# A change to a kernel

A Trainium2 kernel in raw Bass. Each change is traced through the code before it is run; then its result is given, and at the end why.

## The inputs

From the reference program:

~~~python
D_MODEL = 1024
BATCH = 1
SEQ = 256
DEPTH = 2
DEC_BATCH = 8
DEC_SEQ = 4
PAST_LEN = 256
PAGE_SIZE = 128
N_HEADS = 8
HEAD_DIM = D_MODEL // N_HEADS
IDX_HEADS = 8
IDX_DIM = 64
IDX_TOPK = 256
IDX_QBLOCK = 64
ATTN_SCALE = HEAD_DIM ** -0.5
ATTN_SPLITS = (N_HEADS * HEAD_DIM,
               2 * N_HEADS * HEAD_DIM,
               3 * N_HEADS * HEAD_DIM,
               3 * N_HEADS * HEAD_DIM + IDX_HEADS * IDX_DIM,
               3 * N_HEADS * HEAD_DIM + IDX_HEADS * IDX_DIM + IDX_DIM)
ATTN_IN = 3 * N_HEADS * HEAD_DIM + IDX_HEADS * IDX_DIM + IDX_DIM + IDX_HEADS
GM_CHUNK = 128
GM_WIDTH = D_MODEL
GM_GROUPS = 8
GM_GROUP_DIM = GM_WIDTH // GM_GROUPS
D_FF = 2816
N_EXPERTS = 8
TOP_K_EXPERTS = 2
D_FF_EXPERT = 3584
N_ATTN_LAYERS = (DEPTH + 1) // 2
N_GMLP_LAYERS = DEPTH // 2
EPS = 1e-6
NEG = -1e30
kernel_name = 'dsa_gmlp_hybrid_step'
~~~

The reference program's inputs, by name, type and shape:

~~~text
x_prompt: float32 [1, 256, 1024]
x_sample: float32 [8, 4, 1024]
cache_k: float32 [1, 20, 128, 8, 128]
cache_v: float32 [1, 20, 128, 8, 128]
cache_kidx: float32 [1, 20, 128, 64]
page_table: int32 [8, 2]
norm_mix: float32 [2, 1024]
norm_ffn: float32 [2, 1024]
attn_w_in: float32 [1, 1024, 3656]
attn_g_q: float32 [1, 128]
attn_g_k: float32 [1, 128]
attn_g_kidx: float32 [1, 64]
attn_w_out: float32 [1, 1024, 1024]
gm_w_in: float32 [1, 1024, 2048]
gm_ln_g: float32 [1, 1024]
gm_ln_b: float32 [1, 1024]
gm_w_s: float32 [1, 8, 128, 128]
gm_b_s: float32 [1, 8, 128]
gm_w_out: float32 [1, 1024, 1024]
ffn_w_gate: float32 [1, 1024, 2816]
ffn_w_up: float32 [1, 1024, 2816]
ffn_w_down: float32 [1, 2816, 1024]
moe_w_router: float32 [1, 1024, 8]
moe_w_gate: float32 [1, 8, 1024, 3584]
moe_w_up: float32 [1, 8, 1024, 3584]
moe_w_down: float32 [1, 8, 3584, 1024]
~~~

## The kernel

This version passes the check below. Parts that the changes do not touch are left out, as marked.

~~~python
import itertools
from contextlib import ExitStack
import concourse.bass as bass
from concourse import mybir
from concourse.alu_op_type import AluOpType as ALU
F32 = mybir.dt.float32
F32R = mybir.dt.float32r
I32 = mybir.dt.int32
ACT = mybir.ActivationFunctionType
AX = mybir.AxisListType
P = 128
D = 1024
KD = D // P
NP = 256
NSEQ, TS = 8, 4
NS = NSEQ * TS
T = NP + NS
ROWS = [P, P, NS]
H, HD = 8, 128
# ... lines 20 to 26 left out
E = 8
CH = 512
NCH = DFE // CH
# ... lines 30 to 39 left out
QU = 4
WRING = 4
NV = 5
WD = 3
# ... lines 44 to 55 left out
class Bank:
# ... lines 57 to 59 left out
    def add(self, name, consumer):
        self.index[name] = len(self.order)
        self.order.append(consumer)
    def ap(self, name):
        return self.banks[self.index[name] % len(self.banks)]
    def full(self, name):
        return self.full_sem, self.index[name] + 1
    def freed(self, name):
        n = self.index[name]
        who = self.order[n]
        return self.freed_sem[who], self.order[:n + 1].count(who)
    def free_sem(self, name):
        return self.freed_sem[self.order[self.index[name]]]
    def room(self, engine, name):
        n = self.index[name] - len(self.banks)
        if n >= 0:
            who = self.order[n]
            engine.wait_ge(self.freed_sem[who], self.order[:n + 1].count(who))
def build(nc, a, out):
    ctx = ExitStack()
    def sem(name):
        return ctx.enter_context(nc.semaphore(name))
    def sb(name, shape, dt=F32, stack=None):
        return (stack or ctx).enter_context(nc.sbuf_tensor(name, shape, dt))
    def both(name, shape, stack=None):
        with ExitStack() as under:
            bits12 = sb(name + "_r", shape, F32R, stack=under)
        return sb(name, shape, stack=stack), bits12
# ... lines 88 to 95 left out
    assert IH * T + NSEQ * NS + T + 2 * WS + 2 * NS * IH <= SLOT
# ... lines 97 to 99 left out
    ones = sb("ones", [P, P])
    upper = sb("upper", [P, P])
    iota = sb("iota", [P, P])
    epst = sb("epst", [P, 1])
    trunk = ExitStack()
    xT = sb("xT", [P, KD, T], stack=trunk)
    hT, hT_r = both("hT", [P, KD, T], trunk)
    bmask = sb("bmask", [NS, NSEQ], stack=trunk)
# ... lines 108 to 113 stand in the diff
    under.close()
    tok = sb("tok", [P, 3, D], stack=early)
    vmask3 = sb("vmask3", [NS, TS, NSEQ], stack=early)
    vmask = sb("vmask", [NS, TS], stack=early)
    selm = sb("selm", [P, 2, NS], stack=early)
# ... lines 119 to 161 left out
    pt_i = sb("pt_i", [1, NSEQ * PAGES], I32, stack=early)
    pair_sel = sb("pair_sel", [P, H, 2 * TS], stack=early)
    kipT = sb("kipT", [P, NSEQ * PAGES, P], stack=early)
    kip = sb("kip", [P, NSEQ * PAGES, 2, ID], stack=early)
    early.close()
    dense = ExitStack()
    wd = sb("wd", [P, WD, 1024], F32R, stack=dense)
    hL, hL_r = both("hL", [P, KD, T], dense)
    ffn = ExitStack()
# ... lines 171 to 176 stand in the diff
    gu = sb("gu", [P, KD, T], stack=gm)
    lng = sb("lng", [P, D], stack=gm)
    lnb = sb("lnb", [P, D], stack=gm)
    wsr = sb("wsr", [P, 8, P], stack=gm)
    wsT = sb("wsT", [P, 8, P], stack=gm)
    wsS = sb("wsS", [NS, 8, NS], stack=gm)
    wst4 = sb("wst4", [NS, 8, TS], stack=gm)
    bsb = sb("bsb", [P, 8, P], stack=gm)
    bn = sb("bn", [P, 3, 12], stack=gm)
    mv = sb("mv", [P, 3, 4], stack=gm)
    gm.close()
    dense.close()
    trunk.close()
# ... lines 190 to 229 left out
    a_full, a_act, a_dve = sem("a_full"), sem("a_act"), sem("a_dve")
    b_full, b_act, b_dve = sem("b_full"), sem("b_act"), sem("b_dve")
    A = Bank(banks[0:6], a_full, {"act": a_act, "dve": a_dve})
    B = Bank(banks[6:8], b_full, {"act": b_act, "dve": b_dve})
    w_in = [sem(f"w_in{i}") for i in range(RING)]
    x_in = [sem(f"x_in{i}") for i in range(3)]
    par_in, pt_in, kip_in, gm_in, wr_in, ws_in = (sem(n) for n in
        ("par_in", "pt_in", "kip_in", "gm_in", "wr_in", "ws_in"))
    const, zeros, chain, achain, pchain = (sem(n) for n in ("const", "zeros", "chain", "achain", "pchain"))
    sq_act, sq_dve, root, h_ready = (sem(n) for n in ("sq_act", "sq_dve", "root", "h_ready"))
    par_ok, kisq_ok, kiroot, kiT_ok, kip2_ok, kieps_ok = (sem(n) for n in ("par_ok", "kisq_ok", "kiroot", "kiT_ok", "kip2_ok", "kieps_ok"))
    hg_ready = sem("hg_ready")
    score_ok, masked, smask_ok, selw_ok = (sem(n) for n in ("score_ok", "masked", "smask_ok", "selw_ok"))
    qsq, qroot, qk_ok = (sem(n) for n in ("qsq", "qroot", "qk_ok"))
    neg_ok, exp_ok, p_ok = (sem(n) for n in ("neg_ok", "exp_ok", "p_ok"))
    kt_free, part_used = sem("kt_free"), sem("part_used")
    v_head, v_tail, v_used, o_used = (sem(n) for n in ("v_head", "v_tail", "v_used", "o_used"))
    pair_ok, stat_zero, stat_head = (sem(n) for n in ("pair_ok", "stat_zero", "stat_head"))
    stored = sem("stored")
    ln_ok, lnroot, ws_ok, wsS_ok = (sem(n) for n in ("ln_ok", "lnroot", "ws_ok", "wsS_ok"))
    mk_ok, mix_ok, ln_bad = (sem(n) for n in ("mk_ok", "mix_ok", "ln_bad"))
    moe_zero, neg_m1, ex_ok, sel_ok, items_ok = (sem(n) for n in ("moe_zero", "neg_m1", "ex_ok", "sel_ok", "items_ok"))
# ... lines 252 to 257 stand in the diff
    ro_full, xgr_ok = sem("ro_full"), sem("xgr_ok")
    heTh_ok, xgh_ok, hoh_ok, yh_ok = (sem(n) for n in ("heTh_ok", "xgh_ok", "hoh_ok", "yh_ok"))
    sg_ok, he_ok, heT_ok, xg_ok, pickT_ok, y_ok, pick_ok, sc_ok = (sem(n) for n in
        ("sg_ok", "he_ok", "heT_ok", "xg_ok", "pickT_ok", "y_ok", "pick_ok", "sc_ok"))
    SCORES = {3 + g: g for g in range(6)}
# ... lines 263 to 268 left out
    B.add(("ssq", 0), "act")
# ... lines 270 to 290 left out
    for half in range(2):
# ... lines 292 to 294 left out
        for half in range(2):
# ... lines 296 to 318 left out
    for i in range(NSEQ // 2):
        A.add(("ov", i, 0), "act")
        A.add(("ov", i, 1), "dve")
    B.add("so", "act")
    for m in range(KD):
# ... lines 324 to 330 stand in the diff
    B.add(("ssq", 2), "act")
    for half in range(2):
        for m in range(3):
            A.add(("gv", m, half), "act")
# ... lines 335 to 341 stand in the diff
        A.add(("mix", g), "dve")
    for m in range(KD):
        A.add(("go", m), "dve")
        if m == 4:
            for t in range(3):
                A.add(("xo", t, 0), "act")
    B.add("rtT", "dve")
    B.add("rt", "dve")
# ... lines 350 to 352 left out
        for half in range(2):
# ... lines 354 to 374 left out
        last = min(4 * i + 3, NFB - 1)
        stream += [(("fg", i), A.full(("fg", last))), (("fu", i), A.full(("fu", last)))]
    for half in range(2):
# ... lines 378 to 385 left out
    for n, (name, _) in enumerate(stream):
# ... lines 387 to 393 left out
    for half in range(2):
        quarters += [(("v", half), "rows", q) for q in range(QU)]
    F0 = len(quarters)
    for f in range(NFB):
        quarters += [(("fg", f // 4), "cols", f % 4), (("fu", f // 4), "cols", f % 4)]
    for half in range(2):
        for part in range(3):
            quarters += [(("fd", half, part), "rows", q) for q in range(min(8, NFB - 8 * part) // 2)]
    for half in range(2):
# ... lines 403 to 405 left out
    first_of = {}
    for n, (tile, _, _) in enumerate(quarters):
        first_of.setdefault(tile, n)
    VQ0 = first_of["v", 0]
    FD0, GV0, GU0, GO0 = (first_of[t] for t in (("fd", 0, 0), ("gv", 0), ("gu", 0), ("go", 0)))
# ... lines 411 to 414 left out
        width = min(CH, DFF - CH * tile[1]) if tile[0] in ("fg", "fu") else CH
# ... lines 416 to 425 left out
    def of_pair(g, pg, e, part, bank=None):
# ... lines 427 to 478 left out
    def _(sp):
# ... lines 480 to 483 left out
        for n, (name, _) in enumerate(stream):
# ... lines 485 to 520 left out
            elif name[0] == "fd":
                _, half, part = name
# ... lines 523 to 531 left out
        def expert_tile(e, g, kind, c):
# ... lines 533 to 537 left out
            else:
                chunks = a["moe_w_down"][0].rearrange("e (c f) d -> (e c) f d", c=NCH)
# ... lines 540 to 559 left out
    def _(pool):
        done = [0]
        def link(ins):
            done[0] += 1
            ins.then_inc(pchain, 1)
            pool.wait_ge(pchain, done[0])
# ... lines 566 to 624 left out
        last = nc.gpsimd.memset(htok[2 * NS:P, 4, :].bitcast(F32), 0.0)
        last.then_inc(moe_zero, 1)
    @block.scalar
    def _(act):
        nonlocal N_STORED
        done = [0]
        def link(ins):
            done[0] += 1
            ins.then_inc(achain, 1)
            act.wait_ge(achain, done[0])
        def copy(dst, src):
            return nc.scalar.activation(dst, src, ACT.Copy)
        def store(dst, src):
            nonlocal N_STORED
            N_STORED += 1
            act.dma_start(dst, src).then_inc(stored, 16)
        split = [0]
        def heads_before(stop):
            while split[0] < stop:
                n = split[0]
                act.wait_ge(*arrived_at[quarters[n][0]])
                ahead, first = (WRING, 0) if n < F0 else (WD, F0)
                if n >= first + ahead:
                    act.wait_ge(d_used, n - ahead + 1)
                copy(its_heads(n), in_tile(n)).then_inc(d_head, 1)
                split[0] += 1
        def h_heads(ready, seen, src=hL):
            for c in range(KD):
                act.wait_ge(ready, seen + c + 1)
                copy(hT_r[:, c, :], src[:, c, :]).then_inc(h_head, 1)
        start_counters(act, pickT_ok)
        act.dma_start(xin[:, 0, :], x_prompt[0:P, :]).then_inc(x_in[0], 16)
        for r, w in enumerate((a["norm_mix"][0], a["norm_ffn"][0], a["norm_mix"][1], a["norm_ffn"][1])):
            act.dma_start(small[8 * r:8 * r + 8, :], w.rearrange("(c p) -> c p", p=P)).then_inc(par_in, 16)
        act.dma_start(small[32:33, :], a["attn_g_q"]).then_inc(par_in, 16)
# ... lines 660 to 671 stand in the diff
        nc.scalar.activation(hT[:, 4:8, :], xT[:, 4:8, :], ACT.Square).then_inc(sq_act, 1)
        act.wait_ge(zeros, 1)
        def take_qi(p):
            act.wait_ge(*A.full(("qi", p)))
            bank = A.ap(("qi", p))
# ... lines 677 to 680 left out
            last.then_inc(a_act, 1)
        take_qi(0)
        act.wait_ge(*B.full(("ssq", 0)))
        nc.scalar.activation(rt[:], B.ap(("ssq", 0))[:, 0:T], ACT.Sqrt, bias=epst[:, 0:1], scale=1.0 / D)\
          .then_inc(b_act, 1)
        take_qi(2)
        act.wait_ge(sq_dve, 1)
# ... lines 688 to 690 left out
        nc.scalar.activation(kisq[:], A.ap("ki")[:, 0:T], ACT.Square).then_inc(kisq_ok, 1)
        act.wait_ge(*B.full("kissq"))
        nc.scalar.activation(rt[:], B.ap("kissq")[:, 0:T], ACT.Sqrt, scale=1.0 / P).then_inc(b_act, 1)
        heads_before(3)
        for q in range(4):
            act.wait_ge(*A.full(("kipt", q)))
            copy(kipT[:, 4 * q:4 * q + 4, :], A.ap(("kipt", q))[:].rearrange("p (a s) -> p a s", a=4)).then_inc(a_act, 1)
        def take_indexer(n):
            if n == 0:
# ... lines 700 to 702 left out
                copy(kitok[0:NS, 2, :], kio[0:NS, 2, 0:ID]).then_inc(a_act, 1)
                for g in range(2):
                    act.wait_ge(*A.full(("iss", g)))
                    nc.scalar.activation(rls[:, g, :], A.ap(("iss", g))[:, 0:WS], ACT.Relu, scale=ID ** -0.5)\
                      .then_inc(a_act, 1)
            elif n in SCORES:
                g = SCORES[n]
                act.wait_ge(h_tail, KD)
                act.wait_ge(*A.full(("is", g)))
                nc.scalar.activation(rl[:, g, :], A.ap(("is", g))[:], ACT.Relu, scale=ID ** -0.5).then_inc(a_act, 1)
        for n in range(17):
            if n < 16:
# ... lines 715 to 717 left out
                nc.scalar.activation(sq2[:, n % 2, :], A.ap(("qk", n))[:, 0:T], ACT.Square).then_inc(qsq, 1)
                heads_before(n + 1 + WRING)
            if n >= 1:
# ... lines 721 to 724 left out
                nc.scalar.activation(rt2[:, j % 2, :], B.ap(("qkn", j))[:, 0:T], ACT.Sqrt, bias=epst[:, 0:1],
                                     scale=1.0 / HD).then_inc(b_act, 1)
# ... lines 727 to 733 left out
        for half in range(2):
# ... lines 735 to 755 left out
        def take_kt(n):
# ... lines 757 to 759 left out
            copy(KT[:, n % 2, 0:4, :], A.ap(("ktr", n, 0))[:].rearrange("p (h s) -> p h s", h=4)).then_inc(a_act, 1)
# ... lines 761 to 765 left out
        def take_pair(i):
# ... lines 767 to 769 left out
            copy(so_sb[:, i % 2, 0:CH], A.ap(("ov", i, 0))[:]).then_inc(a_act, 1)
        take_kt(0)
        value_head(0)
        for b in range(NSEQ):
# ... lines 774 to 776 left out
            if 1 <= b <= NU:
# ... lines 778 to 781 left out
                copy(PT[:, u % 2, :], A.ap(("pt", u))[:]).then_inc(a_act, 1)
            if 2 * b + 2 < NPG:
                take_kt(2 * b + 2)
            if 2 <= b <= NU + 1:
# ... lines 786 to 789 left out
                copy(hT[:, hs[0]:hs[0] + nh, P * i:P * i + P],
                     A.ap(("o", u))[:, 0:nh * P].rearrange("p (h t) -> p h t", h=nh)).then_inc(a_act, 1)
        act.wait_ge(*B.full("st"))
        act.wait_ge(stored, 16 * N_STORED)
        copy(stS, B.ap("st")[:]).then_inc(b_act, 1)
        act.wait_ge(*B.full("stn"))
        copy(stN, B.ap("stn")[0:NS, 0:H * NS]).then_inc(b_act, 1)
# ... lines 797 to 809 left out
        for n in range(3, NPG):
            value_head(n)
            if n % 4 == 3 and n > 4:
                take_pair(n // 4 - 1)
        take_pair(NSEQ // 2 - 1)
# ... lines 815 to 837 stand in the diff
        act.dma_start(lng[:], a["gm_ln_g"][0:1, :].broadcast_to([P, D])).then_inc(gm_in, 16)
# ... lines 839 to 864 stand in the diff
        def half_squares(m, half):
            r = ROWS[m]
            out = xtok[0:r, m, CH:D] if half == 0 else squares[0:r, m, :]
            nc.scalar.activation(out, A.ap(("xo", m, half))[0:r, :], ACT.Square,
                                 accum_out=ss[0:r, half, m:m + 1]).then_inc(ss_ok, 1)
        def take_xtok(m, half):
            r = ROWS[m]
            copy(xtok[0:r, m, CH * half:CH * half + CH], A.ap(("xo", m, half))[0:r, :]).then_inc(a_act, 1)
        nc.scalar.activation(rtok[0:1, 3:4], epst[0:1, 0:1], ACT.Sqrt)
        act.wait_ge(ss_zero, 1)
        for m in range(KD):
            heads_before(min(GO0 + m + 1 + WD, GO0 + KD))
            act.wait_ge(*A.freed(("go", m)))
            nc.scalar.activation(uT[:, m, :], xT[:, m, :], ACT.Copy, scale=gT[:, 24 + m:25 + m]).then_inc(uT_ok, 1)
# ... lines 879 to 887 left out
        nc.scalar.activation(rtok[:, 0:3], ss[:, 0, 0:3], ACT.Sqrt, bias=epst[:, 0:1], scale=1.0 / D).then_inc(rroot, 1)
# ... lines 889 to 892 left out
        for m in range(3):
            for half in range(2):
                act.wait_ge(*A.full(("ho", m, half)))
                r = ROWS[m]
                nc.scalar.activation(token_rows(m, 0)[:, CH * half:CH * half + CH], A.ap(("ho", m, half))[0:r, :], ACT.Copy,
                                     scale=rtok[0:r, m:m + 1]).then_inc(hoh_ok, 1)
# ... lines 899 to 910 left out
        def silu(i, c):
            nc.scalar.activation(he[:], banks[c % NCH % 2][:], ACT.Silu).then_inc(sg_ok, 1)
# ... lines 913 to 915 left out
        act.wait_ge(*B.full("rt"))
# ... lines 917 to 919 left out
        for half in range(2):
            take_rows(half + 1, banks[6 + half], half)
        for half in range(2):
            act.wait_ge(ga_full, half + 1)
            take_gathered(banks[6 + half], half)
        for m in range(3):
            act.wait_ge(neg_m1, m + 1)
            nc.scalar.activation(ex[0:ROWS[m], m, :], lg[0:ROWS[m], m, 0:E], ACT.Exp,
                                 bias=cden[0:ROWS[m], m, 0:1]).then_inc(ex_ok, 1)
# ... lines 929 to 972 left out
    def _(dve):
        v = nc.vector
        done = [0]
        def link(ins):
            done[0] += 1
            ins.then_inc(chain, 1)
            dve.wait_ge(chain, done[0])
        split, turned = [VQ0], [KD]
        def tails_before(stop):
            while split[0] < stop:
                n = split[0]
                dve.wait_ge(d_head, n + 1)
                v.tensor_tensor(in_tile(n, ring_r), in_tile(n), its_heads(n).bitcast(F32), ALU.subtract)\
                 .then_inc(d_tail, 1)
                split[0] += 1
        def h_tail_of(c):
# ... lines 989 to 1008 stand in the diff
        for c in range(KD):
            dve.wait_ge(*A.full(("xt", c)))
            if c == 0:
                dve.wait_ge(*A.freed("par"))
            v.tensor_scalar(hE[:, c, :], A.ap(("xt", c))[:, 0:T], gT[:, c:c + 1], None, ALU.mult).then_inc(hg_ready, 1)
            v.tensor_copy(xT[:, c, :], A.ap(("xt", c))[:, 0:T]).then_inc(a_dve, 1)
# ... lines 1015 to 1017 left out
        link(v.tensor_scalar(madd_t[:], vmask[:], 1.0, -NEG, ALU.subtract, ALU.mult))
        dve.wait_ge(sq_act, 1)
        link(v.tensor_tensor(hT[:, 0:4, :], hT[:, 0:4, :], hT[:, 4:8, :], ALU.add))
        link(v.tensor_tensor(hT[:, 0:2, :], hT[:, 0:2, :], hT[:, 2:4, :], ALU.add))
        v.tensor_tensor(hT[:, 0, :], hT[:, 0, :], hT[:, 1, :], ALU.add).then_inc(sq_dve, 1)
        dve.wait_ge(zeros, 1)
        def take_qi(p):
# ... lines 1025 to 1030 left out
            last.then_inc(a_dve, 1)
        take_qi(1)
        dve.wait_ge(*B.freed(("ssq", 0)))
# ... lines 1034 to 1037 left out
        for c in range(KD):
            v.tensor_tensor(hN[:, c, :], hE[:, c, :], rt[:], ALU.mult).then_inc(h_ready, 1)
# ... lines 1040 to 1042 left out
        v.scalar_tensor_tensor(out=kiT[:], in0=A.ap("ki")[:, 0:T], scalar=gT[:, 34:35], in1=rt[:],
                               op0=ALU.mult, op1=ALU.mult).then_inc(a_dve, 1)
        dve.wait_ge(*A.full("wi"))
        v.tensor_scalar(wi[:], A.ap("wi")[:, 0:2 * IH].rearrange("p (m h) -> p m h", m=2), IH ** -0.5, None, ALU.mult)
        v.tensor_scalar(wiT[:], A.ap("wi")[0:IH, 64:64 + NS], IH ** -0.5, None, ALU.mult).then_inc(a_dve, 1)
        dve.wait_ge(*A.freed("wi"))
        for c in range(KD):
            dve.wait_ge(h_head, c + 1)
            v.tensor_tensor(hE_r[:, c, :], hN[:, c, :], hT_r[:, c, :].bitcast(F32), ALU.subtract).then_inc(h_tail, 1)
        dve.wait_ge(*A.full("wrep"))
        v.tensor_tensor(selw[:, 0, :], selm[:, 0, :], A.ap("wrep")[:, 0:NS], ALU.mult)
        v.tensor_tensor(selw[:, 1, :], selm[:, 1, :], A.ap("wrep")[:, 0:NS], ALU.mult).then_inc(a_dve, 1)
        def take_sample_scores():
            dve.wait_ge(*A.full("isel"))
            v.tensor_copy(scs[:], A.ap("isel")[0:NS, 0:WS]).then_inc(a_dve, 1)
# ... lines 1058 to 1107 left out
        for n in range(16):
            dve.wait_ge(*B.freed(("qkn", n)))
            link(v.reciprocal(rt2[:, n % 2, :], rt2[:, n % 2, :]))
            dst, g = (qT, 32) if n < 8 else (kT, 33)
# ... lines 1112 to 1123 left out
        for _ in choosing:
# ... lines 1125 to 1142 left out
        def take_kt(n):
# ... lines 1144 to 1146 left out
            v.tensor_copy(KT[:, n % 2, 4:8, :], A.ap(("ktr", n, 1))[:].rearrange("p (h s) -> p h s", h=4))\
             .then_inc(a_dve, 1)
# ... lines 1149 to 1152 left out
        def take_pair(i):
# ... lines 1154 to 1156 left out
            v.tensor_copy(so_sb[:, i % 2, CH:D], A.ap(("ov", i, 1))[:]).then_inc(a_dve, 1)
# ... lines 1158 to 1172 left out
        v.tensor_copy(maddr[:], A.ap("mrep")[:, 0:PAST + NS]).then_inc(a_dve, 1)
# ... lines 1174 to 1184 left out
        for g in range(2):
            dve.wait_ge(stat_head, g + 1)
            for pg in range(PAGES):
                for e in range(2):
                    last = v.tensor_tensor(of_pair(g, pg, e, 1), of_pair(g, pg, e, 0, A.ap(("spt", g))),
                                           of_pair(g, pg, e, 0).bitcast(F32), ALU.subtract)
            last.then_inc(a_dve, 1)
# ... lines 1192 to 1195 left out
        take_pair(NSEQ // 2 - 1)
        def residual(name, m):
            dve.wait_ge(*A.full((name, m)))
            v.tensor_tensor(xT[:, m, :], xT[:, m, :], A.ap((name, m))[:, 0:T], ALU.add).then_inc(a_dve, 1)
        dve.wait_ge(stored, 16 * 9)
# ... lines 1201 to 1226 stand in the diff
        for m in range(3):
            if m:
                tails_before(GU0 + WD + m)
            r = ROWS[m]
            for half in range(2):
                dve.wait_ge(*A.freed(("gv", m, half)))
                v.bn_stats(bn[0:r, m, 6 * half:6 * half + 6], gv[0:r, m, CH * half:CH * half + CH]).then_inc(ln_bad, 1)
# ... lines 1234 to 1259 stand in the diff
            v.tensor_tensor(hL[:, g, 0:NP].rearrange("p (c i) -> p c i", c=2),
                            bank[:, 0:NP].rearrange("p (c i) -> p c i", c=2),
                            bsb[:, g, :].unsqueeze(1).broadcast_to([P, 2, P]), ALU.add)
            v.tensor_tensor(hL[:, g, NP:T].rearrange("p (b i) -> p b i", i=TS),
# ... lines 1264 to 1270 stand in the diff
        h_tail_of(KD - 1)
        for m in range(KD):
            tails_before(GO0 + min(m + 1 + WD, KD))
            residual("go", m)
        dve.wait_ge(*B.full("rtT"))
        v.tensor_copy(lgT[:], B.ap("rtT")[0:E, 0:T]).then_inc(b_dve, 1)
# ... lines 1277 to 1279 left out
        v.reciprocal(rtok[:, 0:3], rtok[:, 0:3]).then_inc(rroot, 1)
        dve.wait_ge(rroot, 2)
        dve.wait_ge(moe_zero, 1)
        dve.wait_ge(*B.full("rt"))
        for m in range(3):
            r = ROWS[m]
            last = v.tensor_scalar(lg[0:r, m, 0:E], B.ap("rt")[0:r, E * m:E * m + E], rtok[0:r, m:m + 1], None, ALU.mult)
        last.then_inc(b_dve, 1)
        dve.wait_ge(*B.freed("rt"))
        for m in range(3):
            r = ROWS[m]
            link(v.max(r8[0:r, m, :], lg[0:r, m, 0:E]))
            v.tensor_scalar(cden[0:r, m, 0:1], r8[0:r, m, 0:1], -1.0, None, ALU.mult).then_inc(neg_m1, 1)
# ... lines 1293 to 1299 left out
        for m in range(3):
            for half in range(2):
                r, part = ROWS[m], slice(CH * half, CH * half + CH)
                dve.wait_ge(hoh_ok, 2 * m + half + 1)
                v.scalar_tensor_tensor(out=token_rows(m, 1)[:, part], in0=A.ap(("ho", m, half))[0:r, :],
                                       scalar=rtok[0:r, m:m + 1], in1=token_rows(m, 0)[:, part].bitcast(F32),
                                       op0=ALU.mult, op1=ALU.subtract).then_inc(a_dve, 1)
# ... lines 1307 to 1320 left out
        v.tensor_copy(pos[0:NS, 2, :], A.ap("pos")[0:NS, 2 * E:3 * E]).then_inc(a_dve, 1)
# ... lines 1322 to 1355 left out
        def hidden(i, c):
            dve.wait_ge(sg_ok, i * NCH + (c + 1))
            v.tensor_tensor(he[:], he[:], banks[2 + c % NCH % 2][:], ALU.mult).then_inc(he_ok, 1)
# ... lines 1359 to 1362 left out
        for half in range(2):
# ... lines 1364 to 1404 left out
            add_back(last_item + 1, k, banks[END_BANK[k]])
    @block.tensor
    def _(pe):
        mm = nc.tensor.matmul
# ... lines 1409 to 1420 stand in the diff
            for c in range(k):
                if ready is not None:
                    pe.wait_ge(ready[0], ready[1] + c)
                last = mm(A.ap(group)[0:width, 0:ncols], tile[:, c, col:col + width], rhs[:, c, 0:ncols],
                          start=(c == 0), stop=(c == k - 1))
            last.then_inc(a_full, 1)
        def three(out, w_h, w_l, x_h, x_l, start, stop, weights_stay=True):
            def product(w, x, **flags):
                return mm(out, w, x, **flags) if weights_stay else mm(out, x, w, **flags)
# ... lines 1430 to 1443 stand in the diff
        def to_tokens(group, src, m, half, ready):
            A.room(pe, group)
            pe.wait_ge(*ready)
            r = ROWS[m]
            for j in range(4):
                last = tr(A.ap(group)[0:r, P * j:P * j + P], src[:, 4 * half + j, P * m:P * m + r], ident[:])
            last.then_inc(a_full, 1)
        def project_tokens_split(name, half, n0, tails, seen=None):
            for m in range(3):
                A.room(pe, (name, m, half))
            for q in range(QU):
                pe.wait_ge(*its_tails_ready(n0 + q))
                if seen is not None:
                    pe.wait_ge(h_tail, seen + 2 * q + 2)
                w_h, w_l = its_heads(n0 + q), in_tile(n0 + q, ring_r)
                for m in range(3):
                    tokens = slice(P * m, P * m + ROWS[m])
                    for j in range(2):
                        c = 2 * q + j
                        read, last = three(A.ap((name, m, half))[0:ROWS[m], :], w_h[:, j, :], w_l[:, j, :],
# ... lines 1464 to 1467 left out
                read.then_inc(d_used, 1)
# ... lines 1469 to 1481 left out
        for p in range(4):
            project(("qi", p), w3("qi"), P * p, (hg_ready, 1) if p == 0 else None, hE)
            if p == 1:
                B.room(pe, ("ssq", 0))
                pe.wait_ge(sq_dve, 1)
                mm(B.ap(("ssq", 0))[:, 0:T], ones[:], hT[:, 0, :], start=True, stop=True).then_inc(b_full, 1)
# ... lines 1488 to 1564 left out
        for half in range(2):
# ... lines 1566 to 1629 left out
        mm(A.ap("mrep")[:, 0:PAST + NS], rep32[:], madd_s[:], start=True, stop=True).then_inc(a_full, 1)
# ... lines 1631 to 1646 left out
        def values_of_pair(i):
# ... lines 1648 to 1650 left out
            for n in range(4 * i, 4 * i + 4):
                pe.wait_ge(v_tail, n + 1)
                left = stat[:, n % 2, n // 2, :]
                for half in range(2):
                    part = slice(CH * half, CH * half + CH)
                    read = mm(outs[half], left, value_heads(n)[:, part], start=(n == 4 * i), stop=False)
                read.then_inc(v_used, 1)
# ... lines 1658 to 1662 left out
        def heads_of_pair(i):
# ... lines 1664 to 1669 left out
            last.then_inc(b_full if i == NSEQ // 2 - 1 else o_used, 1)
        values_of_pair(0)
        for h in range(H):
            mm(so[:, NS * h:NS * h + NS], tok[0:NS, 2, P * h:P * h + P], own[:, NS * h:NS * h + NS],
               start=(h == 0), stop=False, skip_group_check=True)
        pe.wait_ge(pair_ok, 1)
        for i in range(1, NSEQ // 2):
            values_of_pair(i)
            heads_of_pair(i - 1)
        heads_of_pair(NSEQ // 2 - 1)
        for m in range(KD):
            weights(("wo", m // 4))
            if m == 0:
# ... lines 1683 to 1696 stand in the diff
                    w_h, w_l = its_heads(n), in_tile(n, ring_r)
                    for j in range(2):
                        f = 8 * part + 2 * q + j
# ... lines 1700 to 1705 stand in the diff
                            if f == NFB - 1:
                                last.then_inc(a_full, 1)
                    read.then_inc(d_used, 1)
# ... lines 1709 to 1717 stand in the diff
            for j in range(4):
                last = tr(A.ap(("wst", q))[:, P * j:P * j + P], wsr[:, 4 * q + j, :], ident[:])
            last.then_inc(a_full, 1)
        for c in range(KD):
            project_split(("gu", c), GU0 + c, hL_r)
            if c == 1:
                A.room(pe, "wsr")
                pe.wait_ge(ws_ok, 1)
                mm(A.ap("wsr")[0:NS, 0:8 * TS], rep4[:], wsT[0:TS, :, 0:TS], start=True, stop=True).then_inc(a_full, 1)
        pe.wait_ge(ln_ok, 4)
        pe.wait_ge(wsS_ok, 1)
# ... lines 1729 to 1791 left out
        def half_tile(i, n, kind, c):
            h = n % 2
            pe.wait_ge(q_tail, i * HI + (U0 + n + 1))
            w_h, w_l = hi_buf(n), lo_buf(n)
# ... lines 1796 to 1821 left out
        for half in range(2):
            gather_rows(half, banks[6 + half])
        for half in range(2):
# ... lines 1825 to 1894 left out
def kernel(**inputs):
# ... lines 1896 to 1905 left out
    for name, shape in OUTS.items():
        outs[name] = nc.dram_tensor(f"out_{name}", shape, F32, kind="ExternalOutput").ap()
# ... lines 1908 to 1911 left out
~~~

## The check

Each version is built for the chip and then run in the instruction-level simulator with its race detector on. The run must end, and the outputs must be finite and agree with the reference within bounds. A version can fail by a data race, a semaphore race, a deadlock, NaN or inf, wrong values, a read of memory that it has not written, or a refusal by the build. The simulator fills memory that was never written with NaN and refuses most reads of bytes that still belong to an earlier tile.

## Change 1, to the kernel above

~~~diff
--- before.py
+++ after.py
@@ -108,6 +108,7 @@
     rep4 = sb("rep4", [TS, NS], stack=trunk)
     gT = sb("gT", [P, 35], stack=trunk)
     rt = sb("rt", [P, T], stack=trunk)
+    rk = sb("rk", [P, 4], stack=trunk)
     early = ExitStack()
     under = ExitStack()
     hE, hE_r = both("hE", [P, KD, T], under)
@@ -171,6 +172,8 @@
     hh = sb("hh", [P, NFB, T], F32R, stack=ffn)
     hhl, hhl_r = both("hhl", [P, NFB, T], ffn)
     sg = sb("sg", [P, 2, T], stack=ffn)
+    hU = sb("hU", [P, KD, T], F32R, stack=ffn)
+    usq = sg
     ffn.close()
     gm = ExitStack()
     gv = sb("gv", [P, 3, D], stack=gm)
@@ -252,6 +255,8 @@
     d_head, d_tail, p_tail, d_used = (sem(n) for n in ("d_head", "d_tail", "p_tail", "d_used"))
     h_head, h_tail, hh_head, hh_tail = (sem(n) for n in ("h_head", "h_tail", "hh_head", "hh_tail"))
     q_head, q_tail, q_used = sem("q_head"), sem("q_tail"), sem("q_used")
+    usq_ok, usum_ok, r_ok, rk_ok, silu_ok, prod_ok, gelu_ok = (sem(n) for n in
+        ("usq_ok", "usum_ok", "r_ok", "rk_ok", "silu_ok", "prod_ok", "gelu_ok"))
     ss_zero, ss_ok, ssum_ok, rroot, uT_ok, wrg_ok = (sem(n) for n in
         ("ss_zero", "ss_ok", "ssum_ok", "rroot", "uT_ok", "wrg_ok"))
     t_full, pg_full, ga_full, sc_full = (sem(n) for n in ("t_full", "pg_full", "ga_full", "sc_full"))
@@ -324,7 +329,7 @@
         A.add(("wo", m), "dve")
     B.add(("ssq", 1), "act")
     for f in range(NFB):
-        A.add(("fg", f), "act")
+        A.add(("fg", f), "dve")
         A.add(("fu", f), "dve")
     for m in range(KD):
         A.add(("fd", m), "dve")
@@ -335,7 +340,7 @@
     for q in range(2):
         A.add(("wst", q), "act")
     for c in range(KD):
-        A.add(("gu", c), "act")
+        A.add(("gu", c), "dve")
         if c == 1:
             A.add("wsr", "dve")
     for g in range(8):
@@ -660,12 +665,15 @@
         act.dma_start(small[33:34, :], a["attn_g_k"]).then_inc(par_in, 16)
         act.dma_start(small[34:35, 0:ID], a["attn_g_kidx"]).then_inc(par_in, 16)
         act.dma_start(small[34:35, ID:P], a["attn_g_kidx"]).then_inc(par_in, 16)
-        def squares_and_root(n, xt_ready):
-            act.wait_ge(*xt_ready)
-            nc.scalar.activation(hT[:, 0:4, :], xT[:, 0:4, :], ACT.Square).then_inc(sq_act, 1)
-            act.wait_ge(*B.full(("ssq", n)))
-            nc.scalar.activation(rt[:], B.ap(("ssq", n))[:, 0:T], ACT.Sqrt, bias=epst[:, 0:1], scale=1.0 / D)\
-              .then_inc(b_act, 1)
+        def raw_heads(n, name, chunks, dst):
+            for m in chunks:
+                act.wait_ge(*A.freed((name, m)))
+                nc.scalar.activation(dst[:, m, :], xT[:, m, :], ACT.Copy, scale=gT[:, 8 * n + m:8 * n + m + 1])\
+                  .then_inc(h_head, 1)
+                k = KD * (n - 1) + m
+                if k >= 2:
+                    act.wait_ge(usum_ok, k - 1)
+                nc.scalar.activation(usq[:, m % 2, :], xT[:, m, :], ACT.Square).then_inc(usq_ok, 1)
         act.wait_ge(*A.freed(("xt", 3)))
         nc.scalar.activation(hT[:, 0:4, :], xT[:, 0:4, :], ACT.Square)
         act.wait_ge(*A.freed(("xt", KD - 1)))
@@ -815,23 +823,30 @@
         act.wait_ge(*B.full("so"))
         copy(hT[:, :, NP:T], B.ap("so")[:, 0:H * NS].rearrange("p (h q) -> p h q", h=H)).then_inc(b_act, 1)
         def hidden_head(f):
-            act.wait_ge(*A.freed(("fu", f)))
+            act.wait_ge(prod_ok, f + 1)
             copy(hh[:, f, :], hhl[:, f, :]).then_inc(hh_head, 1)
         act.wait_ge(stored, 16 * N_STORED)
         heads_before(F0 + WD)
-        squares_and_root(1, A.freed(("wo", KD - 1)))
-        h_heads(h_ready, KD)
+        raw_heads(1, "wo", range(KD), hU)
+        nc.scalar.activation(rk[0:1, 3:4], epst[0:1, 0:1], ACT.Sqrt)
         for f in range(NFB):
-            act.wait_ge(*A.full(("fg", f)))
-            if f >= 2:
-                act.wait_ge(*A.freed(("fu", f - 2)))
-            nc.scalar.activation(sg[:, f % 2, :], A.ap(("fg", f))[:, 0:T], ACT.Silu).then_inc(a_act, 1)
             heads_before(F0 + 2 * f + 1 + WD)
+            if f == 0:
+                act.wait_ge(*B.full(("ssq", 1)))
+                nc.scalar.activation(rt[:], B.ap(("ssq", 1))[:, 0:T], ACT.Sqrt, bias=epst[:, 0:1], scale=1.0 / D)\
+                  .then_inc(b_act, 1)
+            act.wait_ge(*A.freed(("fg", f)))
+            nc.scalar.activation(sg[:, f % 2, :], sg[:, f % 2, :], ACT.Silu).then_inc(silu_ok, 1)
             if f >= 1:
                 hidden_head(f - 1)
             heads_before(F0 + 2 * f + 2 + WD)
         hidden_head(NFB - 1)
+        heads_before(first_of["fd", 1, 0] + WD - 1)
+        raw_heads(2, "fd", range(4), hT_r)
+        heads_before(GV0 + WD - 1)
+        raw_heads(2, "fd", range(4, KD), hT_r)
         heads_before(GV0 + WD)
+        nc.scalar.activation(rk[0:1, 3:4], epst[0:1, 0:1], ACT.Sqrt)
         act.wait_ge(*A.freed(("fd", KD - 1)))
         act.dma_start(wr[:], a["moe_w_router"][0].rearrange("(k p) e -> p k e", p=P)).then_inc(wr_in, 16)
         act.dma_start(wsr[:], a["gm_w_s"][0].rearrange("g i j -> i g j")).then_inc(ws_in, 16)
@@ -839,26 +854,31 @@
         act.dma_start(lnb[:], a["gm_ln_b"][0:1, :].broadcast_to([P, D])).then_inc(gm_in, 16)
         act.dma_start(bsb[:].rearrange("p g i -> p (g i)"),
                       a["gm_b_s"].rearrange("o g i -> o (g i)").broadcast_to([P, 8 * P])).then_inc(gm_in, 16)
-        squares_and_root(2, A.freed(("fd", KD - 1)))
-        h_heads(h_ready, 2 * KD)
+        heads_before(GV0 + QU + WD - 1)
+        act.wait_ge(*B.full(("ssq", 2)))
+        sums = B.ap(("ssq", 2))
+        nc.scalar.activation(rk[:, 0:2], sums[:, T:T + 2 * E:E], ACT.Sqrt, bias=epst[:, 0:1], scale=1.0 / D)
+        nc.scalar.activation(rk[0:NS, 2:3], sums[0:NS, T + 2 * E:T + 2 * E + 1], ACT.Sqrt, bias=epst[0:NS, 0:1],
+                             scale=1.0 / D)
+        nc.scalar.activation(rt[:], sums[:, 0:T], ACT.Sqrt, bias=epst[:, 0:1], scale=1.0 / D).then_inc(b_act, 1)
         for half in range(2):
             heads_before(GV0 + QU * half + QU + WD)
             for m in range(3):
                 act.wait_ge(*A.full(("gv", m, half)))
+                act.wait_ge(rk_ok, 1)
                 r = ROWS[m]
-                nc.scalar.activation(gv[0:r, m, CH * half:CH * half + CH], A.ap(("gv", m, half))[0:r, :], ACT.Gelu)\
-                  .then_inc(a_act, 1)
+                nc.scalar.activation(gv[0:r, m, CH * half:CH * half + CH], A.ap(("gv", m, half))[0:r, :], ACT.Gelu,
+                                     scale=rk[0:r, m:m + 1]).then_inc(a_act, 1)
         for q in range(2):
             act.wait_ge(*A.full(("wst", q)))
             copy(wsT[:, 4 * q:4 * q + 4, :], A.ap(("wst", q))[:].rearrange("p (g i) -> p g i", g=4)).then_inc(a_act, 1)
+        act.wait_ge(ln_ok, 1)
+        nc.scalar.activation(mv[:, 0:2, 2:3], mv[:, 0:2, 1:2], ACT.Sqrt, bias=epst[:, 0:1])
+        nc.scalar.activation(mv[0:NS, 2, 2:3], mv[0:NS, 2, 1:2], ACT.Sqrt, bias=epst[0:NS, 0:1]).then_inc(lnroot, 1)
         for c in range(KD):
             heads_before(GU0 + c + 1 + WD)
-            act.wait_ge(*A.full(("gu", c)))
-            nc.scalar.activation(gu[:, c, :], A.ap(("gu", c))[:, 0:T], ACT.Gelu).then_inc(a_act, 1)
-            if c == 2:
-                act.wait_ge(ln_ok, 1)
-                nc.scalar.activation(mv[:, 0:2, 2:3], mv[:, 0:2, 1:2], ACT.Sqrt, bias=epst[:, 0:1])
-                nc.scalar.activation(mv[0:NS, 2, 2:3], mv[0:NS, 2, 1:2], ACT.Sqrt, bias=epst[0:NS, 0:1]).then_inc(lnroot, 1)
+            act.wait_ge(*A.freed(("gu", c)))
+            nc.scalar.activation(gu[:, c, :], gu[:, c, :], ACT.Gelu).then_inc(gelu_ok, 1)
         act.wait_ge(ln_ok, 4)
         store(o_gv, gv[0:NS, 2, :])
         h_heads(mix_ok, 0)
@@ -989,20 +1009,18 @@
             turned[0] += 1
             dve.wait_ge(h_head, turned[0])
             v.tensor_tensor(hL_r[:, c, :], hL[:, c, :], hT_r[:, c, :].bitcast(F32), ALU.subtract).then_inc(h_tail, 1)
-        def norm(n, xt_ready, dst=None):
-            if xt_ready:
-                dve.wait_ge(*xt_ready)
-            v.tensor_tensor(hT[:, 4:8, :], xT[:, 4:8, :], xT[:, 4:8, :], ALU.mult).then_inc(sq_dve, 1)
-            dve.wait_ge(*B.freed(("ssq", n)))
-            link(v.reciprocal(rt[:], rt[:]))
-            for c in range(KD):
-                v.scalar_tensor_tensor(out=(hT if dst is None else dst)[:, c, :], in0=xT[:, c, :],
-                                       scalar=gT[:, 8 * n + c:8 * n + c + 1],
-                                       in1=rt[:], op0=ALU.mult, op1=ALU.mult).then_inc(h_ready, 1)
-                if dst is hL and c >= 1:
-                    h_tail_of(c - 1)
-            if dst is hL:
-                h_tail_of(KD - 1)
+        def raw_tail(n, m, heads):
+            turned[0] += 1
+            dve.wait_ge(h_head, turned[0])
+            v.scalar_tensor_tensor(out=hL_r[:, m, :], in0=xT[:, m, :], scalar=gT[:, 8 * n + m:8 * n + m + 1],
+                                   in1=heads[:, m, :].bitcast(F32), op0=ALU.mult, op1=ALU.subtract).then_inc(h_tail, 1)
+            k = KD * (n - 1) + m
+            dve.wait_ge(usq_ok, k + 1)
+            if m == 0:
+                v.tensor_copy(rt[:], usq[:, 0, :]).then_inc(usum_ok, 1)
+            else:
+                dve.wait_ge(usum_ok, k)
+                v.tensor_tensor(rt[:], rt[:], usq[:, m % 2, :], ALU.add).then_inc(usum_ok, 1)
         start_counters(dve, sc_ok, y_ok, q_tail)
         dve.wait_ge(*A.full("par"))
         v.tensor_copy(gT[:], A.ap("par")[:, 0:35]).then_inc(a_dve, 1)
@@ -1201,26 +1219,47 @@
         tails_before(F0 + WD)
         for m in range(KD):
             residual("wo", m)
-        norm(1, A.freed(("wo", KD - 1)), hL)
+            if m:
+                raw_tail(1, m - 1, hU)
+        raw_tail(1, KD - 1, hU)
+        tails_before(F0 + 1 + WD)
+        dve.wait_ge(*B.freed(("ssq", 1)))
+        v.reciprocal(rt[:], rt[:]).then_inc(r_ok, 1)
+        dve.wait_ge(r_ok, 1)
         def hidden_tail(f):
             dve.wait_ge(hh_head, f + 1)
             v.tensor_tensor(hhl_r[:, f, :], hhl[:, f, :], hh[:, f, :].bitcast(F32), ALU.subtract)\
              .then_inc(hh_tail, 1)
         for f in range(NFB):
+            dve.wait_ge(*A.full(("fg", f)))
+            if f >= 2:
+                dve.wait_ge(prod_ok, f - 1)
+            v.tensor_tensor(sg[:, f % 2, :], A.ap(("fg", f))[:, 0:T], rt[:], ALU.mult).then_inc(a_dve, 1)
             tails_before(F0 + 2 * f + 1 + WD)
-            dve.wait_ge(*A.full(("fu", f)))
-            dve.wait_ge(*A.freed(("fg", f)))
-            v.tensor_tensor(hhl[:, f, :], sg[:, f % 2, :], A.ap(("fu", f))[:, 0:T], ALU.mult).then_inc(a_dve, 1)
             if f >= 1:
                 hidden_tail(f - 1)
+            dve.wait_ge(*A.full(("fu", f)))
+            v.tensor_tensor(hhl[:, f, :], A.ap(("fu", f))[:, 0:T], rt[:], ALU.mult).then_inc(a_dve, 1)
+            dve.wait_ge(*A.freed(("fu", f)))
+            dve.wait_ge(silu_ok, f + 1)
+            v.tensor_tensor(hhl[:, f, :], hhl[:, f, :], sg[:, f % 2, :], ALU.mult).then_inc(prod_ok, 1)
             tails_before(F0 + 2 * f + 2 + WD)
         hidden_tail(NFB - 1)
-        tails_before(first_of["fd", 1, 0] + WD)
-        for m in range(KD):
-            residual("fd", m)
-            if m == 3:
-                tails_before(GV0 + WD)
-        norm(2, A.freed(("fd", KD - 1)), hL)
+        tails_before(first_of["fd", 1, 0] + WD - 1)
+        for half in range(2):
+            for m in range(4 * half, 4 * half + 4):
+                residual("fd", m)
+                if m > 4 * half:
+                    raw_tail(2, m - 1, hT_r)
+            raw_tail(2, 4 * half + 3, hT_r)
+            if half == 0:
+                tails_before(GV0 + WD - 1)
+        tails_before(GV0 + QU + WD - 1)
+        dve.wait_ge(*B.freed(("ssq", 2)))
+        v.reciprocal(rk[:, 0:2], rk[:, 0:2])
+        v.reciprocal(rk[0:NS, 2:3], rk[0:NS, 2:3]).then_inc(rk_ok, 1)
+        v.reciprocal(rt[:], rt[:]).then_inc(r_ok, 1)
+        dve.wait_ge(r_ok, 2)
         dve.wait_ge(wr_in, 16)
         v.tensor_tensor(wrg[:], wr[:], gT[:, 24:32].unsqueeze(2).broadcast_to([P, KD, E]), ALU.mult).then_inc(wrg_ok, 1)
         tails_before(GU0 + WD)
@@ -1234,26 +1273,39 @@
             dve.wait_ge(ln_bad, 2 * m + 2)
             ins = v.bn_aggr(mv[0:r, m, 0:2], bn[0:r, m, :])
         ins.then_inc(ln_ok, 1)
-        dve.wait_ge(*A.full("wsr"))
-        v.tensor_copy(wst4[:], A.ap("wsr")[0:NS, 0:8 * TS].rearrange("p (g i) -> p g i", g=8)).then_inc(a_dve, 1)
-        dve.wait_ge(*A.freed("wsr"))
-        for g in range(8):
-            last = v.tensor_tensor(wsS[:, g, :].rearrange("p (b i) -> p b i", i=TS),
-                                   wst4[:, g, :].unsqueeze(1).broadcast_to([NS, NSEQ, TS]),
-                                   bmask[:].unsqueeze(2).broadcast_to([NS, NSEQ, TS]), ALU.mult)
-        last.then_inc(wsS_ok, 1)
-        dve.wait_ge(lnroot, 1)
-        link(v.reciprocal(mv[:, 0:2, 3:4], mv[:, 0:2, 2:3]))
-        link(v.reciprocal(mv[0:NS, 2, 3:4], mv[0:NS, 2, 2:3]))
-        dve.wait_ge(gm_in, 48)
-        for m in range(3):
-            r = ROWS[m]
-            link(v.tensor_scalar(gv[0:r, m, :], gv[0:r, m, :], mv[0:r, m, 0:1], mv[0:r, m, 3:4],
-                                 ALU.subtract, ALU.mult))
-            link(v.tensor_tensor(gv[0:r, m, :], gv[0:r, m, :], lng[0:r, :], ALU.mult))
-            v.tensor_tensor(gv[0:r, m, :], gv[0:r, m, :], lnb[0:r, :], ALU.add).then_inc(ln_ok, 1)
-            tails_before(GU0 + WD + 3 + m)
-        tails_before(GO0 + WD)
+        def row_norm():
+            dve.wait_ge(lnroot, 1)
+            link(v.reciprocal(mv[:, 0:2, 3:4], mv[:, 0:2, 2:3]))
+            link(v.reciprocal(mv[0:NS, 2, 3:4], mv[0:NS, 2, 2:3]))
+            dve.wait_ge(gm_in, 48)
+            for m in range(3):
+                r = ROWS[m]
+                link(v.tensor_scalar(gv[0:r, m, :], gv[0:r, m, :], mv[0:r, m, 0:1], mv[0:r, m, 3:4],
+                                     ALU.subtract, ALU.mult))
+                yield
+                link(v.tensor_tensor(gv[0:r, m, :], gv[0:r, m, :], lng[0:r, :], ALU.mult))
+                yield
+                v.tensor_tensor(gv[0:r, m, :], gv[0:r, m, :], lnb[0:r, :], ALU.add).then_inc(ln_ok, 1)
+                yield
+        norming = row_norm()
+        for c in range(KD):
+            dve.wait_ge(*A.full(("gu", c)))
+            v.tensor_tensor(gu[:, c, :], A.ap(("gu", c))[:, 0:T], rt[:], ALU.mult).then_inc(a_dve, 1)
+            tails_before(GU0 + c + 1 + WD)
+            if c == 1:
+                dve.wait_ge(*A.full("wsr"))
+                v.tensor_copy(wst4[:], A.ap("wsr")[0:NS, 0:8 * TS].rearrange("p (g i) -> p g i", g=8)).then_inc(a_dve, 1)
+                dve.wait_ge(*A.freed("wsr"))
+                for g in range(8):
+                    last = v.tensor_tensor(wsS[:, g, :].rearrange("p (b i) -> p b i", i=TS),
+                                           wst4[:, g, :].unsqueeze(1).broadcast_to([NS, NSEQ, TS]),
+                                           bmask[:].unsqueeze(2).broadcast_to([NS, NSEQ, TS]), ALU.mult)
+                last.then_inc(wsS_ok, 1)
+            else:
+                for _ in range(1 if c == 0 else 2):
+                    next(norming, None)
+        for _ in norming:
+            pass
         for g in range(8):
             dve.wait_ge(*A.full(("mix", g)))
             bank = A.ap(("mix", g))
@@ -1264,7 +1316,7 @@
                             bank[:, NP:T].rearrange("p (b i) -> p b i", i=TS),
                             bsb[:, g, 0:TS].unsqueeze(1).broadcast_to([P, NSEQ, TS]), ALU.add).then_inc(a_dve, 1)
             dve.wait_ge(*A.freed(("mix", g)))
-            dve.wait_ge(*A.freed(("gu", g)))
+            dve.wait_ge(gelu_ok, g + 1)
             v.tensor_tensor(hL[:, g, :], hL[:, g, :], gu[:, g, :], ALU.mult).then_inc(mix_ok, 1)
             if g:
                 h_tail_of(g - 1)
@@ -1409,12 +1461,16 @@
         tr = nc.tensor.transpose
         def weights(name):
             pe.wait_ge(*arrived_at[name])
-        def ssq(n):
+        def sum_of_squares(n):
+            bank = B.ap(("ssq", n))
             B.room(pe, ("ssq", n))
-            pe.wait_ge(sq_act, n + 1)
-            pe.wait_ge(sq_dve, n + 1)
-            for c in range(KD):
-                last = mm(B.ap(("ssq", n))[:, 0:T], ones[:], hT[:, c, :], start=(c == 0), stop=(c == KD - 1))
+            pe.wait_ge(usum_ok, KD * n)
+            last = mm(bank[:, 0:T], ones[:], rt[:], start=True, stop=True)
+            if n == 2:
+                for m in range(3):
+                    r = ROWS[m]
+                    last = mm(bank[0:r, T + E * m:T + E * m + E], rt[:, P * m:P * m + r], ones[:, 0:E],
+                              start=True, stop=True)
             last.then_inc(b_full, 1)
         def project(group, tile, col, ready, rhs=hT, k=KD, width=P, ncols=T):
             A.room(pe, group)
@@ -1430,14 +1486,14 @@
             product(w_h, x_h, start=start, stop=False)
             read = product(w_h, x_l, start=False, stop=False)
             return read, product(w_l, x_h, start=False, stop=stop)
-        def project_split(group, n, tails, ready=None):
+        def project_split(group, n, tails, ready=None, heads=hT_r):
             A.room(pe, group)
             pe.wait_ge(*its_tails_ready(n))
             w_h, w_l = its_heads(n), in_tile(n, ring_r)
             for c in range(KD):
                 if ready is not None:
                     pe.wait_ge(h_tail, ready + c)
-                read, last = three(A.ap(group)[:, 0:T], w_h[:, c, :], w_l[:, c, :], hT_r[:, c, :],
+                read, last = three(A.ap(group)[:, 0:T], w_h[:, c, :], w_l[:, c, :], heads[:, c, :],
                                    tails[:, c, :], c == 0, c == KD - 1)
             read.then_inc(d_used, 1)
             last.then_inc(a_full, 1)
@@ -1683,14 +1739,13 @@
                 pe.wait_ge(*A.freed(("o", NU - 1)))
                 pe.wait_ge(*B.freed("so"))
             project(("wo", m), w3(("wo", m // 4)), P * (m % 4), None)
-        ssq(1)
         for f in range(NFB):
-            project_split(("fg", f), F0 + 2 * f, hL_r, KD + 1 if f == 0 else None)
-            project_split(("fu", f), F0 + 2 * f + 1, hL_r)
+            project_split(("fg", f), F0 + 2 * f, hL_r, KD + 1 if f == 0 else None, hU)
+            if f == 0:
+                sum_of_squares(1)
+            project_split(("fu", f), F0 + 2 * f + 1, hL_r, None, hU)
         n = FD0
         for half in range(2):
-            for m in range(4):
-                A.room(pe, ("fd", 4 * half + m))
             for part in range(3):
                 for q in range(min(8, NFB - 8 * part) // 2):
                     pe.wait_ge(*its_tails_ready(n))
@@ -1700,6 +1755,8 @@
                         if half == 0:
                             pe.wait_ge(hh_tail, f + 1)
                         for m in range(4):
+                            if f == 0:
+                                A.room(pe, ("fd", 4 * half + m))
                             cols_ = slice(P * m, P * m + P)
                             read, last = three(A.ap(("fd", 4 * half + m))[:, 0:T], w_h[:, j, cols_], w_l[:, j, cols_],
                                                hh[:, f, :], hhl_r[:, f, :], f == 0, f == NFB - 1)
@@ -1709,9 +1766,10 @@
                     n += 1
                 if part < 2:
                     last.then_inc(part_used, 1)
-        ssq(2)
         for half in range(2):
             project_tokens_split("gv", half, GV0 + QU * half, hL_r, 2 * KD if half == 0 else None)
+            if half == 0:
+                sum_of_squares(2)
         pe.wait_ge(ws_in, 16)
         for q in range(2):
             A.room(pe, ("wst", q))
~~~

### Trace

1. Hunks in order.
   - SBUF: `rk` [P,4] in trunk; `hU` [P,KD,T] F32R in ffn; `usq` aliases `sg`.
   - Seven semaphores are added.
   - Bank consumers: `fg` and `gu` move from act to dve.
   - ACT: `raw_heads` replaces `squares_and_root`; the hidden loop, the `fd` phase, the `gv` scale, the `gu` loop and the place of `ln_ok`/`lnroot` change.
   - DVE: `raw_tail` replaces `norm`; the hidden loop, `rk`/`rt` reciprocals, the `row_norm` generator and the `gelu_ok` wait change.
   - PE: `sum_of_squares` reads `rt`; `project_split` takes `heads`; the `fd` room moves inside the loop.

2. Is the `rt` accumulation ordered? `raw_tail(1,0)` copies `usq[:,0]` after `usq_ok` 1 and raises `usum_ok` to 1. For m=1 it waits `usum_ok` 1, and for m=7 it waits 7 and ends at 8. PE waits `usum_ok` 8 and then 16. ACT writes `rt` only after `B.full(("ssq", n))`. DVE takes it back after `B.freed`. ACT's square for k waits `usum_ok, k - 1`, so k=2 waits for the read of slot 0 by k=0. The alias with `sg` holds too: `raw_heads(2)` follows `hidden_head(NFB - 1)`, which waited for the last product. Ordered.

3. Do the `h_head`/`h_tail` counts survive? `turned` starts at 8. `raw_tail(1)` takes it to 16 and `raw_tail(2)` to 24, one increment per chunk on each side. PE waits `KD + 1 + c` = 9..16 for `fg` 0 and `2 * KD + 2q + 2` = 18..24 for `gv`. These match.

4. Is the hidden loop live?
   - At f=0 ACT goes to F0+4 heads, needing `d_used` F0+1, which PE gives after `fg` 0. PE then runs the sum, ACT takes the root, and DVE takes the reciprocal behind `r_ok`.
   - DVE scales `fg` 0 into `sg[:,0]`, ACT waits `A.freed(("fg", 0))`, applies Silu and gives `silu_ok` 1. DVE needs that only for its product.
   - At f=10 DVE's `hidden_tail(9)` needs `hh_head` 10, which ACT gives after Silu 10. That Silu needs only the `fg` 10 scaling, already issued.
   - At f=21 the same pattern ends in `hidden_head(21)`, which waits `prod_ok` 22.
   No cycle here.

5. Does the `fd` phase hold? There are 11 tiles per half. ACT goes to FD0+13 heads, which needs `d_used` FD0+10, met within half 0. It then follows the residuals. PE in half 1 needs rooms for `fd` 6 and 7, six groups back at `fd` 0 and 1. DVE frees them before it asks for more tiles. ACT's GV0+2 heads need `d_used` FD0+21. This closes.

6. Is the second sum legal? Columns T=288 to 312 fit the 512-word bank, and each matmul writes disjoint columns with no later accumulation. The Trainium skill's PSUM page says a first-matmul flag clears bits and leaves the data, so finished columns survive. `sums[:, T:T + 2 * E:E]` gives columns 288 and 296, two elements for `rk[:, 0:2]`. `rk[0:NS,2:3]` reads column 304. All are written first.

7. Does gm overlay anything newly live? `hh` and `hhl` take 2*22*288*4 = 50688 bytes at the start of ffn. The printed gm tiles sum to about 43.3 KB, so they stay below `sg` and `hU`. The loads into them follow `A.freed(("fd", KD - 1))`. For `hU` over earlier attention buffers during `wo`, the placement of many of those buffers is in lines left out, so no finding rests on that.

8. How far do the heads run before the `gu` loop? After GV0+6 and the root, the ACT half loop calls `heads_before(GV0 + QU * half + QU + WD)`, giving GV0+7 and then GV0+11. The `gv` tiles occupy GV0..GV0+7, because `project_tokens_split` uses `GV0 + QU * half` plus q. The stream is consumed in order with `gu` next, so GU0 is at least GV0+8. Before the `gu` loop `d_head` is therefore at most GU0+3.

9. What does ACT wait on next? It copies the two `wst` banks and then meets the moved `act.wait_ge(ln_ok, 1)`. Only after that does the `gu` loop call `heads_before(GU0 + c + 1 + WD)`, whose c=0 trip would raise `d_head` to GU0+4. The old wait sat inside the loop at c=2, when GU0+6 heads had already been issued.

10. Who raises `ln_ok` to 1? DVE does, at `ins.then_inc(ln_ok, 1)` after the `bn_aggr` instructions. Ahead of that is the unchanged loop:
   `for m in range(3): if m: tails_before(GU0 + WD + m)`.
   At m=0 there is no call, and `split` already stands at GU0+3 from `tails_before(GU0 + WD)`. The two `bn_stats` run. At m=1 the target is GU0+4, so the loop takes n = GU0+3 and executes `dve.wait_ge(d_head, n + 1)` = GU0+4. The available value is GU0+3.

11. Can another engine raise `d_head`? The printed increments come from `heads_before` on ACT, and that instruction lies behind ACT's `ln_ok` wait. Could a further `ln_ok` increment release ACT? The others are in `row_norm`, on DVE after this point and behind `lnroot`, which is also ACT's and follows the same wait. ACT waits for DVE's `ln_ok`, and DVE waits for ACT's head of tile GU0+3. A surplus of heads from an earlier call is excluded: the largest previous target is GV0+11. The cycle is closed.

12. Would PE progress help? PE can run `gu` 0 to 2 on the tiles already split, raising `d_used`. Neither blocked wait reads `d_used`, and PE then stops for the tails of GU0+3.

13. The rest, briefly. The `wsr` work after `gu` 1 and the eight or more `next` calls plus the drain cover nine yields. `gelu_ok` g+1 matches one Gelu per c. Neither is reached.

14. Forecast: the accumulation in `rt` and the alias of `sg` are covered by `usum_ok`, `usq_ok` and `prod_ok`. The moved `ln_ok` wait makes a two-engine cycle on every schedule, with ACT at `ln_ok` 1 and DVE at `d_head` GU0+4. The run should stop there, before any output comparison.

Verdict before the run: it deadlocks (chance of passing: 4 in 100).

### Result

The version deadlocked.

~~~text
DeadlockException: Deadlock detected!
simulate(): machine quiescent with 53 timeline(s) still parked — deadlock:
  core 0 I-1282: parked on SemWait { wait: SyncWait { sync_type: semaphore, id: 157, ant_name: Some("stored"), wait_mode: sem_ge_imm, wait_value: Some(160), wait_reg: None }, receive_overhead_ns: 8 }
  core 0 I-2154: parked on SemWait { wait: SyncWait { sync_type: semaphore, id: 158, ant_name: Some("ln_ok"), wait_mode: sem_ge_imm, wait_value: Some(1), wait_reg: None }, receive_overhead_ns: 8 }
  core 0 I-3876: parked on SemWait { wait: SyncWait { sync_type: semaphore, id: 170, ant_name: Some("d_head"), wait_mode: sem_ge_imm, wait_value: Some(102), wait_reg: None }, receive_overhead_ns: 7 }
[cut]
~~~

## Trying a fix

Steps 9 to 11 found this: I-2154 is ACT at `ln_ok` 1, and I-3876 is DVE at `d_head` 102, which is GU0+4. The `stored` 160 wait likely follows; the message is cut. `ln_ok` must need no further heads; the `gu` loop already requests those tails.

~~~diff
--- before.py
+++ after.py
@@ -1265,6 +1265,4 @@
         tails_before(GU0 + WD)
         for m in range(3):
-            if m:
-                tails_before(GU0 + WD + m)
             r = ROWS[m]
             for half in range(2):
~~~

DVE now reaches `ln_ok` 1 on the `gv` Gelus alone, so ACT passes to `heads_before(GU0 + 4)`, which needs only `gu` 0. DVE asks for that tail after `A.full` of `gu` 0, and the last call still ends at GU0+11. The nine yields get up to 13 `next` calls, and the `a_dve` order stays gu 0, gu 1, `wsr`, gu 2. A fault later in the unreached part or in left-out lines is the remaining risk, and it looks small. Chance of passing: 88 in 100.

The patched version passed the check.

The run confirms that the cycle is gone and that no later fault shows; the patched version was not run on a chip. It cures the fault and gives up the splitting of GU0+3 and GU0+4 between the statistics rows. ACT could instead call `heads_before(GU0 + WD + 2)` before its wait. "`gv` Gelus alone" is false: `dve.wait_ge(wr_in, 16)` also precedes. "needs only `gu` 0" omits `arrived_at`. The `stored` remark was a guess.

## Why change 1 failed

A wait on an in-order engine blocks everything behind it, so the awaited increment may need nothing that the waiting engine issues later. This comes from the code's semaphore waits. Before the change ACT waited at c=2, with heads up to GU0+6 issued, and DVE needed at most GU0+5. A chip would hang as well, since the Trainium skill's page on debugging hangs names unsatisfiable semaphore waits as a cause.

The trace in hindsight. The forecast was right, and for the real cause. Steps 8 to 11 decided it, and they hold.

The tile order in step 8 rested partly on left-out lines, and the parked value agrees with it. Step 12's `gu` 2 depends on `ws_ok`, whose increment is left out. Step 7 left the place of `hU` over earlier buffers open. The patched version keeps that placement, the `usum_ok` scheme and the second sum, and it ran clean in the simulator. The trace named no second fault, and none showed.

To carry over. When a wait is moved ahead of a loop that also feeds another engine, take the feeding counter's value at the new position and compare it with the largest value that the other engine needs before it raises the awaited semaphore.
